# A change to a kernel

A Trainium2 kernel in raw Bass. Each change is traced through the code before it is run; then its result is given, and at the end why.

## The inputs

From the reference program:

~~~python
D_MODEL = 1024
BATCH = 1
SEQ = 256
DEPTH = 2
HEAD_DIM = 64
POOL_WINDOWS = (2, 4, 8, 16)
POOL_GROUPS = 4
POOL_GROUP_DIM = 64
POOL_WIDTH = POOL_GROUPS * POOL_GROUP_DIM
DIFF_HEADS = 4
DIFF_V_DIM = 2 * HEAD_DIM
DIFF_QK_WIDTH = DIFF_HEADS * 2 * HEAD_DIM
DIFF_WIDTH = DIFF_HEADS * DIFF_V_DIM
SB_HEADS = 4
SB_WIDTH = SB_HEADS * HEAD_DIM
FOX_HEADS = 4
FOX_WIDTH = FOX_HEADS * HEAD_DIM
N_BRANCHES = 4
BRANCH_WIDTHS = (POOL_WIDTH, DIFF_WIDTH, SB_WIDTH, FOX_WIDTH)
MIX_WIDTH = POOL_WIDTH + DIFF_WIDTH + SB_WIDTH + FOX_WIDTH
IN_SPLITS = (POOL_WIDTH,
             DIFF_QK_WIDTH, DIFF_QK_WIDTH, DIFF_WIDTH,
             SB_WIDTH, SB_WIDTH, SB_WIDTH,
             FOX_WIDTH, FOX_WIDTH, FOX_WIDTH, FOX_HEADS,
             N_BRANCHES * D_MODEL)
D_IN = sum(IN_SPLITS)
D_FF = -(-(8 * D_MODEL) // (3 * 256)) * 256
Q_BLOCK = 128
ROPE_THETA = 10000.0
NORM_EPS = 1e-6
kernel_name = 'hybrid_gated_parallel_mixers'
_drawn_inputs = setup_inputs
def setup_inputs(seed: int = 0) -> dict:
    key = jax.random.key(seed)
    ks = jax.random.split(key, 22)
    branch_row_scale = jnp.concatenate(
        [jnp.full((w,), w ** -0.5, jnp.float32) for w in BRANCH_WIDTHS])[:, None]
    return {
        'x': _normal(ks[0], (BATCH, SEQ, D_MODEL), 1.0),
        'attn_norm': 1.0 + _normal(ks[1], (DEPTH, D_MODEL), 0.02),
        'ffn_norm': 1.0 + _normal(ks[2], (DEPTH, D_MODEL), 0.02),
        'w_in': _normal(ks[3], (DEPTH, D_MODEL, D_IN), D_MODEL ** -0.5),
        'b_gate': _normal(ks[4], (DEPTH, N_BRANCHES, D_MODEL), 0.1),
        'b_forget': 3.0 + _normal(ks[5], (DEPTH, FOX_HEADS), 0.5),
        'pool_w': _normal(ks[6], (DEPTH, POOL_GROUPS, POOL_GROUP_DIM, POOL_GROUP_DIM), POOL_GROUP_DIM ** -0.5),
        'pool_scale': 1.0 + _normal(ks[7], (DEPTH, POOL_WIDTH), 0.02),
        'diff_q_norm': 1.0 + _normal(ks[8], (DEPTH, HEAD_DIM), 0.02),
        'diff_k_norm': 1.0 + _normal(ks[9], (DEPTH, HEAD_DIM), 0.02),
        'diff_subln': 1.0 + _normal(ks[10], (DEPTH, DIFF_V_DIM), 0.02),
        'lam_q1': _normal(ks[11], (DEPTH, HEAD_DIM), 0.1),
        'lam_k1': _normal(ks[12], (DEPTH, HEAD_DIM), 0.1),
        'lam_q2': _normal(ks[13], (DEPTH, HEAD_DIM), 0.1),
        'lam_k2': _normal(ks[14], (DEPTH, HEAD_DIM), 0.1),
        'fox_q_norm': 1.0 + _normal(ks[15], (DEPTH, HEAD_DIM), 0.02),
        'fox_k_norm': 1.0 + _normal(ks[16], (DEPTH, HEAD_DIM), 0.02),
        'w_branch': _normal(ks[17], (DEPTH, MIX_WIDTH, D_MODEL), 1.0) * branch_row_scale,
        'w_out': _normal(ks[18], (DEPTH, D_MODEL, D_MODEL), D_MODEL ** -0.5),
        'w_ffn_up': _normal(ks[19], (DEPTH, D_MODEL, 2 * D_FF), D_MODEL ** -0.5),
        'w_ffn_down': _normal(ks[20], (DEPTH, D_FF, D_MODEL), D_FF ** -0.5),
    }
def setup_inputs(seed=0):
    import zlib
    import numpy as np
    out = dict(_drawn_inputs(seed))
    spreads = {}
    factors = {'ffn_norm': 3.148,
     'pool_scale': 4.962,
     'diff_q_norm': 5.343,
     'diff_k_norm': 5.142,
     'diff_subln': 5.259,
     'lam_q1': 2.732,
     'lam_q2': 2.81,
     'lam_k2': 2.675,
     'fox_q_norm': 8.0,
     'fox_k_norm': 8.0}
    for name, (base, spread) in spreads.items():
        noise = np.random.default_rng([zlib.crc32(name.encode()), seed]).standard_normal(out[name].shape)
        drawn = base * np.exp(spread * noise) if base else spread * noise
        out[name] = __import__('jax').numpy.asarray(drawn.astype(out[name].dtype))
    for name, factor in factors.items():
        out[name] = (out[name] * factor).astype(out[name].dtype)
    return out
~~~

## The kernel

This version passes the check below. Parts that the changes do not touch are left out, as marked.

~~~python
import math
from contextlib import ExitStack
import numpy as np
import concourse.bass as bass
from concourse import mybir
F32 = mybir.dt.float32
F32R = mybir.dt.float32r
BF16 = mybir.dt.bfloat16
I32 = mybir.dt.int32
ALU = mybir.AluOpType
ACT = mybir.ActivationFunctionType
AX_X = mybir.AxisListType.X
P = 128
TT = 2
SEQ = TT * P
DEPTH = 2
D = 1024
# ... lines 18 to 23 left out
OFF = dict(u=0, dq=256, dk=768, dv=1280, sq=1792, sv=2304, fk=2816, f=3328, gate=3332)
# ... lines 25 to 29 left out
ITEMS = [
    ("dq", "w_in", [(OFF["dq"], 512)], KD),
# ... lines 32 to 72 left out
for _u, (_n, _k) in enumerate(UNITS):
    FIRST.setdefault(ITEMS[_n][0], _u)
LAST = {ITEMS[_n][0]: _u for _u, (_n, _k) in enumerate(UNITS)}
GROUPS = {FIRST["dq"]: 4, LAST[("out", 1)] - 3: 4, FIRST[("ffg", 0)]: 4, U - 4: 4}
# ... lines 77 to 88 left out
def timetable(*entries):
    table = {}
    for slot, stage, *args in entries:
        table.setdefault(slot, []).append((stage, *args))
# ... lines 93 to 106 left out
PE_NEXT = ("tr_norm", "attn", 0, 0)
QK_BANKS = {"dq": "TO", "dk": "AB"}
def stage_parts(stage, *args):
    if stage == "tr_norm":
        which, t, b = args
        return [((stage, which, t, b), "ABTO"[2 * t + b])]
    if stage == "tr_qk":
        return [((stage, args[0], t), QK_BANKS[args[0]][t]) for t in range(TT)]
    if stage == "tr_ss":
        return [((stage, t), "TO"[t]) for t in range(TT)]
    if stage in ("cum", "pool_a", "pool_b", "tr_forget"):
        return [((stage,), "T")]
    if stage == "sb_scores":
        return [((stage, args[0]), "AB")]
    if stage == "sb_out":
        return [((stage, args[0]), "O")]
    if stage == "scores":
        kind, h = args
        return [((stage, kind, h), "AB")]
    if stage == "pv":
        return [((stage, *args), "T" if args == ["fox", 1] else "O")]
    if stage == "tr_merged":
        return [((stage, args[0], t), ("AB", "TO")[args[0]][t]) for t in range(TT)]
    raise ValueError(stage)
STAGE_EVENTS = [e for e, _ in stage_parts(*PE_NEXT)]
for _u in range(U):
    for _s in PE_TIMETABLE.get(_u, []) + PE_MID.get(_u, []):
        STAGE_EVENTS += [e for e, _ in stage_parts(*_s)]
QUAD = 32
NQUAD = P // QUAD
FF_BLOCKS = [4] * NPAIR + [2]
FF_DONE = [FIRST[("ffu", _p)] + 4 for _p in range(NPAIR)] + [LAST["fflast"] + 1]
# ... lines 139 to 154 stand in the diff
        SPREAD_AT.setdefault(_u + AHEAD + _a, []).append((("act", _p), _a))
EARLY = [name for g, size in GROUPS.items() for name, last in LAST.items() if g <= last < g + size]
MIXING_ACT = [
    (4, "qk_norm", "dq"), (8, "ss"), (10, "ss_evac"), (11, "lambda_sums"), (14, "qk_norm", "dk"), (14, "sb_breaks", 0),
    (19, "svfq"), (20, "sb_breaks", 1), (21, "fkfv"), (23, "qk_evac", "dq"), (24, "qk_evac", "dk"), (25, "dv"),
    (26, "sb_evac", 0), (27, "softmax", "diff", 0), (30, "pf"), (30, "fox_forget"), (31, "sb_evac", 1),
    (32, "softmax", "diff", 1), (34, "probs_evac", "diff", 0), (36, "softmax", "diff", 2), (37, "forget_evac"),
    (38, "softmax", "diff", 3), (39, "fox_evac", "fq"), (39, "fox_evac", "fk"), (41, "probs_evac", "diff", 1),
    (42, "probs_evac", "diff", 2), (42, "softmax", "fox", 0), (44, "probs_evac", "diff", 3), (46, "pool_evac_a"),
    (46, "sigmoid", 0, 0), (48, "softmax", "fox", 1), (48, "sigmoid", 0, 1), (48, "sigmoid", 1, 0), (48, "sigmoid", 1, 1),
    (49, "pool_evac_b"), (53, "sigmoid", 2, 1), (53, "sigmoid", 2, 0), (55, "diff_evac", 1), (55, "diff_evac", 0),
    (56, "pv_evac", "fox", 0), (56, "pv_evac", "fox", 1), (60, "sigmoid", 3, 0), (61, "sigmoid", 3, 1), (69, "merged_evac", 0),
    (72, "merged_evac", 1)]
MIXING_DVE = [
    (3, "qk_sums", "dq"), (5, "row_mean"), (5, "qk_norm", "dq"), (7, "lambda_sums"), (7, "ss_evac"), (10, "lambdas"),
    (14, "qk_norm", "dk"), (16, "turn", "dq"), (19, "sb_weights", 0), (19, "sb_turn", 0), (22, "sb_weights", 1),
    (22, "sb_turn", 1), (23, "qk_evac", "dq"), (24, "qk_evac", "dk"), (25, "maxima", "diff", 0), (26, "sb_evac", 0),
    (27, "softmax", "diff", 0), (27, "probs_turn", "diff", 0), (29, "pf"), (29, "fox_norm"), (29, "fox_forget"),
    (30, "maxima", "diff", 1), (31, "sb_evac", 1), (32, "softmax", "diff", 1), (32, "probs_turn", "diff", 1), (32, "gate", 0),
    (32, "cum_evac"), (33, "maxima", "diff", 2), (33, "turn", "fox"), (36, "pv_evac", "diff", 0), (36, "gate", 1),
    (37, "softmax", "diff", 2), (37, "probs_turn", "diff", 2), (37, "maxima", "diff", 3), (39, "softmax", "diff", 3),
    (39, "probs_turn", "diff", 3), (39, "fox_evac", "fq"), (39, "fox_evac", "fk"), (40, "gate", 2), (41, "pv_evac", "diff", 1),
    (41, "maxima", "fox", 0), (41, "pv_evac", "diff", 2), (41, "softmax", "fox", 0), (41, "probs_turn", "fox", 0),
    (44, "gate", 3), (45, "pv_evac", "diff", 3), (46, "diff_norm"), (46, "turn", "diff"), (47, "maxima", "fox", 1),
    (48, "softmax", "fox", 1), (48, "probs_turn", "fox", 1), (49, "gate", 4), (49, "pool_evac_b"), (52, "gate", 5),
    (55, "diff_evac", 1), (55, "diff_evac", 0), (56, "gate", 6), (57, "pv_evac", "fox", 0), (57, "pv_evac", "fox", 1),
    (60, "gate", 7), (69, "merged_evac", 0), (71, "merged_evac", 1)]
def evacuations(mixing, *branches):
    norms = [(0, "residual", "down", 1, 1), (0, "gain", "attn", 1, 1),
             (0, "norm_evac", "attn", 0, 0), (0, "norm_evac", "attn", 0, 1), (0, "squares", "attn", 0),
             (1, "norm_evac", "attn", 1, 0), (1, "norm_evac", "attn", 1, 1), (1, "squares", "attn", 1)]
    ffn = [(F0 - 3, "residual", "out", 0, 0), (F0 - 3, "gain", "ffn", 0, 0),
# ... lines 187 to 223 left out
def constant_blocks():
# ... lines 225 to 249 left out
    return {n: np.ascontiguousarray(b, dtype=np.float32) for n, b in blocks.items()}
def build(nc, x, attn_norm, ffn_norm, w_in, b_gate, w_branch, w_out, w_ffn_up, w_ffn_down, consts, params, turned_x, out):
    cblocks = constant_blocks()
    ccol, ncol = {}, 0
    for name, block in cblocks.items():
# ... lines 255 to 258 left out
    with ExitStack() as ctx:
        def sb(name, shape, dt=F32, stack=ctx, align=32):
# ... lines 261 to 263 left out
        def signal(name, events, more=0):
            events = list(events)
            semaphore = ctx.enter_context(nc.semaphore(name))
            event_order[id(semaphore)] = {e: i + 1 for i, e in enumerate(events)}
            more_in_first[id(semaphore)] = more
            assert len(event_order[id(semaphore)]) == len(events)
            return semaphore
        def nth(semaphore, layer, event):
            order_in_layer = event_order[id(semaphore)]
            if layer == 0 and event in first_norm:
                return first_norm[event]
            return layer * len(order_in_layer) + order_in_layer[event] + more_in_first[id(semaphore)]
# ... lines 276 to 309 left out
        qT = {"dq": queries, "dk": keys, "fq": queries, "fk": keys}
# ... lines 311 to 325 left out
        probs_room = sb("probs_room", [P, 1152], F32, mixing)
# ... lines 327 to 337 left out
        def xn(which, t):
            at, width = {"dq": (2048, 512), "dk": (0, 512), "fq": (512, 256), "fk": (768, 256), "fox": (512, 512)}[which]
# ... lines 340 to 351 left out
        def quads(words):
            return words.rearrange("p (g t k q) -> p g t k q", g=NQUAD, t=TT, k=4)
# ... lines 354 to 357 left out
        def turning(stage):
            kind = stage if isinstance(stage, str) else stage[0]
            blocks = FF_BLOCKS[stage[1]] if kind == "act" else 4
            return (*{"act": normed_place, "dq": unused, "diff": late, "merged": late}.get(kind, early), blocks)
# ... lines 362 to 369 left out
        def probs_blocks(job):
            return probs_spread[job].rearrange("p (g i k q) -> p i k g q", g=NQUAD, i=1 if job[0] == "diff" else 2, k=3)
        def spread_columns(stage, t, blocks):
            return turning(stage)[1][:, :, t, blocks[0]:blocks[1], :].rearrange("p g k q -> p k g q")
        def by_quads(part, blocks, t):
            return part[:, blocks[0]:blocks[1], t * P:(t + 1) * P].rearrange("p k (g q) -> p k g q", g=NQUAD)
# ... lines 376 to 411 left out
        squares = signal("squares", [(w, t) for w in ("dq", "dk", "fq", "fk") for t in range(TT)])
        normed = signal("normed", [(w, t) for w in ("dq", "dk", "fox") for t in range(TT)])
        rotated = signal("rotated", [(w, t) for w in ("dq", "dk", "fq", "fk") for t in range(TT)])
# ... lines 415 to 420 left out
        turned = [(w, t) for w in ("dq", "dk") for t in range(TT)] + ["fq", "fk"]
        qkT_ready = signal("qkT_ready", turned)
        forgetsT_ready = signal("forgetsT_ready", ["both"])
        qkT_hi = signal("qkT_hi", turned)
        sT_hi = signal("sT_hi", range(TT))
        ss_staged = signal("ss_staged", range(TT))
        sT_ready = signal("sT_ready", range(TT))
        sb_broken = signal("sb_broken", range(2))
        sb_w = signal("sb_w", range(2))
        v_ready = signal("v_ready", [(v, t) for v in ("sv", "fv", "dv") for t in range(TT)])
        jobs = JOBS
        maxed = signal("maxed", jobs)
        exped = signal("exped", jobs)
        probs_ready = signal("probs_ready", jobs)
        probsT_ready = signal("probsT_ready", range(4))
        o_d_ready = signal("o_d_ready", range(4))
        o_sq = signal("o_sq", ["squares"])
        o_normed = signal("o_normed", ["normed"])
        lam_exp = signal("lam_exp", ["exp"])
        lam_sum = signal("lam_sum", ["sum", "lam"])
        gate_ready = signal("gate_ready", [(g, t) for g in range(8) for t in range(TT)])
        gate_open = signal("gate_open", [(n, t) for n in range(4) for t in range(TT)])
        gated = signal("gated", [(j, n, t) for j in range(2) for n in range(4) for t in range(TT)])
        summed = signal("summed", [(j, n) for j in range(2) for n in (1, 2)])
        merged_ready = signal("merged_ready", [(j, t) for j in range(2) for t in range(TT)])
        x_out = signal("x_out", [(t, j) for t in range(TT) for j in range(2)])
        x_down = signal("x_down", [(t, j) for t in range(TT) for j in range(2)])
        sumsq = {w: signal(f"sumsq_{w}", [(t, j) for t in range(TT) for j in range(2)]) for w in ("attn", "ffn")}
        hn_ready = {w: signal(f"hn_ready_{w}", [(t, j) for t in range(TT) for j in range(2)], -2 * TT if w == "attn" else 0) for w in ("attn", "ffn")}
        y_ready = {w: signal(f"y_ready_{w}", ["y"]) for w in ("attn", "ffn")}
        ff_sig = signal("ff_sig", [(p, t) for p in range(NPAIR + 1) for t in range(TT)])
        ff_gated = signal("ff_gated", [(p, t) for p in range(NPAIR + 1) for t in range(TT)])
        ff_ready = signal("ff_ready", [(p, t) for p in range(NPAIR + 1) for t in range(TT)])
        turned_stages = list(TURN_AT) + [("act", p) for p in range(NPAIR + 1)]
# ... lines 455 to 462 stand in the diff
        dram_rows = {stage: nc.dram_tensor(f"rows_{stage}", (NQUAD, QUAD, NQUAD, 2 * D // 8), F32, kind="Internal").ap() for stage in BY_DRAM}
        dram_probs = {(kind, h): nc.dram_tensor(f"probs_{kind}{h}", (NQUAD, QUAD, NQUAD, (1 if kind == "diff" else 2) * 96), F32, kind="Internal").ap()
# ... lines 465 to 471 stand in the diff
            engine.wait_ge(probs_back, 16 * NQUAD * nth(probs_back, layer, job))
        def rows_to_dram(engine, layer, stage):
            if layer:
# ... lines 475 to 486 stand in the diff
            engine.wait_ge(probs_turned, nth(probs_turned, layer, job))
            engine.dma_start(dram_probs[job].rearrange("a r b x -> (a r) b x"),
                             probs_turning[job].rearrange("p (b x) -> p b x", b=NQUAD)).then_inc(probs_out, 16)
# ... lines 490 to 495 stand in the diff
                engine.wait_ge(stage_done, nth(stage_done, layer, ("pv", "diff", 3)))
            engine.wait_ge(probs_out, 16 * nth(probs_out, layer, job))
            for b in range(NQUAD):
                engine.dma_start(probs_spread[job][b * QUAD:(b + 1) * QUAD, :].rearrange("p (a x) -> p a x", a=NQUAD),
                                 dram_probs[job][:, :, b, :].rearrange("a r x -> r a x")).then_inc(probs_back, 16)
        def wait_item(engine, layer, name, t):
            if t == 0 and name in EARLY:
                engine.wait_ge(early_done, nth(early_done, layer, name))
            else:
                engine.wait_ge(unit_done, nth(unit_done, layer, LAST[name]))
        def released_by(name, t):
            return {
                "dq": (normed, ("dq", t)), "pf": (u_ready, t), "dk": (normed, ("dk", t)), "ss": (ss_staged, t),
                "svfq": (squares, ("fq", t)), "fkfv": (squares, ("fk", t)), "dv": (v_ready, ("dv", t)),
                "gate": (gate_ready, (name[1], t)), "branch": (gated, (*name[1:], t)),
                "out": (x_out, (t, name[1])), "down": (x_down, (t, name[1])),
                "ffg": (ff_gated, (name[1], t)), "ffu": (ff_ready, (name[1], t)), "fflast": (ff_ready, (NPAIR, t)),
            }[name if isinstance(name, str) else name[0]]
        block = ctx.enter_context(nc.Block())
        @block.sync
        def _(sp):
            filled = [0] * RAW
            def load_unit(g):
                layer, u = divmod(g, U)
                n, k = UNITS[u]
                name, matrix, columns, _ = ITEMS[n]
                if g >= RAW:
                    sp.wait_ge(lo_ready, nth(lo_ready, *divmod(g - RAW, U)))
                rows = weights[matrix][layer, k * P:(k + 2) * P, :].rearrange("(k p) n -> p k n", p=P)
                at = 0
                for c0, w in columns:
                    sp.dma_start(raw[:, g % RAW, :, at:at + w], rows[:, :, c0:c0 + w]).then_inc(raw_loaded[g % RAW], 16)
                    at += w
                    filled[g % RAW] += 16
            def load_parameters(layer):
                sp.dma_start(parameters[:, :], params[layer]).then_inc(params_loaded, 16)
            def load_turned_x(e):
                part = slice(KD + e * 2 * SEQ, KD + (e + 1) * 2 * SEQ)
                sp.dma_start(wide[:, 0, part], turned_x[:, part]).then_inc(turned_x_loaded[e], 16)
            def load_x(t):
                sp.dma_start(x_sb[:, t, :], x[0, t * P:(t + 1) * P, :]).then_inc(x_loaded[t], 16)
            sp.dma_start(wide[:, 0, 0:KD + SEQ], turned_x[:, 0:KD + SEQ]).then_inc(first_x_loaded[0], 16)
            sp.dma_start(wide[:, 0, KD + SEQ:KD + 2 * SEQ], turned_x[:, KD + SEQ:KD + 2 * SEQ]).then_inc(first_x_loaded[1], 16)
            load_turned_x(1)
            tiles = w_in[0, 2 * P:4 * P, OFF["dq"]:OFF["dq"] + NC].rearrange("(k p) n -> k p n", p=P)
            sp.dma_start(raw[:, 1, 0, :], tiles[0]).then_inc(first_tile_loaded[1], 16)
            sp.dma_start(raw[:, 1, 1, :], tiles[1]).then_inc(raw_loaded[1], 16)
            for u in range(2):
                filled[u] += 16
            for g in range(2, 4):
                load_turned_x(g)
                load_unit(g)
            load_unit(4)
            load_unit(5)
            sp.wait_ge(fills_ready, 1)
            for layer in range(DEPTH):
                for u in range(U):
                    if u in BIAS_AT:
                        g = BIAS_AT.index(u)
                        if g >= 2:
                            sp.wait_ge(gate_ready, nth(gate_ready, layer, (g - 2, 1)))
                        elif layer:
                            sp.wait_ge(gate_ready, nth(gate_ready, layer - 1, (6 + g, 1)))
                        sp.dma_start(bias[:, g % 2, :], b_gate[layer, g // 2, (g % 2) * NC:(g % 2 + 1) * NC]
                                     .partition_broadcast(P)).then_inc(bias_loaded[g % 2], 16)
                    if u == O0 + 5:
                        sp.wait_ge(summed, nth(summed, layer, (1, 1)))
                        sp.dma_start(gain_row["ffn"], ffn_norm[layer].partition_broadcast(P)) \
                            .then_inc(gain_loaded["ffn"], 16)
                        if layer + 1 < DEPTH:
                            sp.dma_start(gain_row["attn"], attn_norm[layer + 1].partition_broadcast(P)) \
                                .then_inc(gain_loaded["attn"], 16)
                    if layer + 1 < DEPTH and u == F0 + 8:
                        sp.wait_ge(gated, nth(gated, layer, (1, 3, 1)))
                        load_parameters(layer + 1)
# ... lines 571 to 582 stand in the diff
                            continue
                        if a == "back":
                            rows_from_dram(sp, layer, stage)
                            continue
                        sp.wait_ge(block_turned, nth(block_turned, layer, stage))
                        for b in range(NQUAD):
                            sp.dma_start(spread[b * QUAD:(b + 1) * QUAD, a, :, 0:blocks, :],
                                         turned[a * QUAD:(a + 1) * QUAD, b, :, 0:blocks, :]).then_inc(block_spread, 16)
                    if layer == 0:
                        if u == 2:
                            for t in range(TT):
                                load_x(t)
                        if u == 3:
                            sp.dma_start(con[:, 0:first_band], consts[:, 0:first_band]).then_inc(consts_loaded, 16)
                        if u == 14:
                            sp.dma_start(con[:, first_band:ncol], consts[:, first_band:ncol]).then_inc(bands_loaded, 16)
                        if u == 4:
                            load_parameters(0)
            for t, j in ((0, 0), (0, 1), (1, 0)):
                half = slice(j * NC, (j + 1) * NC)
                sp.wait_ge(x_down, nth(x_down, DEPTH - 1, (t, j)))
                sp.dma_start(out[0, t * P:(t + 1) * P, half], x_sb[:, t, half]).then_inc(stored, 16)
            sp.wait_ge(last_sum, 1)
            sp.dma_start(out[0, P:SEQ, D - NC:D - NC // 2], x_sb[:, 1, D - NC:D - NC // 2]).then_inc(stored, 16)
            sp.wait_ge(stored, 16 * 5)
        @block.gpsimd
        def _(pool):
            steps = [0]
            def count_step():
                steps[0] += 1
                return steps[0]
            pool.memset(forget_rows[:, :], 0.0).then_inc(pool_step, 1)
# ... lines 615 to 621 left out
            half = HD // 2
            for layer in range(DEPTH):
                pool.wait_ge(params_loaded, 16 * (layer + 1))
                pool.tensor_scalar(gains[:, 0:3:2, :], gains[:, 0:3:2, :], HD ** -0.5, None, ALU.mult).then_inc(pool_step, 1)
                pool.wait_ge(pool_step, count_step())
                for i in range(2):
                    g = gains[:, i:i + 1, :].broadcast_to([P, TT, HD])
                    pool.tensor_tensor(ropeA[:, i, :, :], cos, g, ALU.mult)
                    pool.tensor_tensor(ropeB[:, i, :, 0:half], sin[:, :, 0:half], g[:, :, half:HD], ALU.mult)
                    last = pool.tensor_tensor(ropeB[:, i, :, half:HD], sin[:, :, half:HD], g[:, :, 0:half], ALU.mult)
                last.then_inc(tables_ready, 1)
                pool.wait_ge(tables_ready, nth(tables_ready, layer, "rope"))
                def rotate(which, t):
                    i = ("dq", "dk").index(which)
                    pool.wait_ge(normed, nth(normed, layer, (which, t)))
                    x = xn(which, t).rearrange("p (h d) -> p h d", d=HD)
                    ta = scratch(t, TA).rearrange("p (h d) -> p h d", d=HD)
                    tb = scratch(t, TB).rearrange("p (h d) -> p h d", d=HD)
                    pool.tensor_tensor(ta, x, ropeA[:, i, t:t + 1, :].broadcast_to([P, 8, HD]), ALU.mult)
                    pool.tensor_tensor(tb[:, :, 0:half], x[:, :, half:HD],
                                       ropeB[:, i, t:t + 1, 0:half].broadcast_to([P, 8, half]), ALU.mult)
                    pool.tensor_tensor(tb[:, :, half:HD], x[:, :, 0:half],
                                       ropeB[:, i, t:t + 1, half:HD].broadcast_to([P, 8, half]), ALU.mult) \
                                           .then_inc(pool_step, 1)
                    pool.wait_ge(pool_step, count_step())
                    pool.tensor_tensor(x, ta, tb, ALU.add).then_inc(rotated, 1)
                def fox_gain(which, t):
                    i = 2 + ("fq", "fk").index(which)
                    pool.wait_ge(normed, nth(normed, layer, ("fox", t)))
                    pool.tensor_tensor(
                        foxes[which][:, t, :].rearrange("p (h d) -> p h d", d=HD), xn(which, t).rearrange("p (h d) -> p h d", d=HD),
                        gains[:, i:i + 1, :].broadcast_to([P, 4, HD]), ALU.mult).then_inc(rotated, 1)
# ... lines 654 to 667 stand in the diff
                            pool.wait_ge(gated, nth(gated, layer, (j, n, t)))
                            m = merged(t)[:, j * NC:(j + 1) * NC]
                            ins = pool.tensor_tensor(m, m, wide[:, t, n * D + j * NC:n * D + (j + 1) * NC], ALU.add)
                            if n == 3:
                                ins.then_inc(merged_ready, 1)
                            elif t == 1:
                                ins.then_inc(summed, 1)
                                pool.wait_ge(summed, nth(summed, layer, (j, n)))
        @block.scalar
        def _(act):
            steps = [0]
            def count_step():
                steps[0] += 1
                return steps[0]
            loaded = [0] * RAW
            def split_hi(g):
                layer, u = divmod(g, U)
                width = sum(w for _, w in ITEMS[UNITS[u][0]][2])
                loaded[g % RAW] += 16 * len(ITEMS[UNITS[u][0]][2])
                act.wait_ge(raw_loaded[g % RAW], loaded[g % RAW])
                if g >= RING:
                    act.wait_ge(unit_done, nth(unit_done, *divmod(g - RING, U)))
                act.activation(w_hi[:, g % RING, :, 0:width], raw[:, g % RAW, :, 0:width], ACT.Copy).then_inc(hi_ready, 1)
            def lhs_part(layer, event, dst, src, scale=None):
                ins = act.activation(dst, src, ACT.Copy) if scale is None else act.activation(dst, src, ACT.Copy, scale=scale)
                ins.then_inc(lhs_hi, 1)
            def row_squares(layer, which, t):
                for j in range(2):
                    if which == "ffn":
                        act.wait_ge(x_out, nth(x_out, layer, (t, j)))
                    elif layer:
                        act.wait_ge(x_down, nth(x_down, layer - 1, (t, j)))
# ... lines 700 to 735 left out
            def qk_evac(layer, which):
                if which in TURN_AT:
                    wait_spread(act, layer, which)
                for t in range(TT):
                    if which in TURN_AT:
                        src = spread_columns(which, t, (0, 4))
                    else:
                        act.wait_ge(stage_done, nth(stage_done, layer, ("tr_qk", which, t)))
                        src = bank[QK_BANKS[which][t]].rearrange("p (h g q) -> p h g q", h=4, g=NQUAD)
# ... lines 745 to 764 left out
            def dv(layer):
                act.wait_ge(probs_out, 16 * nth(probs_out, layer, ("sb", 0)))
# ... lines 767 to 775 left out
            def sb_breaks(layer, pair):
                act.wait_ge(stage_done, nth(stage_done, layer, ("sb_scores", pair)))
                if pair:
                    act.wait_ge(probs_turned, nth(probs_turned, layer, ("sb", pair - 1)))
                act.activation(stays[:, :, :], bankAB[:, :, 0:384], ACT.Sigmoid, scale=-1.0)
                act.activation(breaks[:, :, :], bankAB[:, :, 0:384], ACT.Sigmoid).then_inc(sb_broken, 1)
            def sb_evac(layer, pair):
                act.wait_ge(stage_done, nth(stage_done, layer, ("sb_out", pair)))
                lhs_part(layer, ("sb", pair), oT[0][:, 6 + pair, :], bank["O"][:, 0:SEQ])
# ... lines 785 to 809 left out
            def probs_evac(layer, kind, h):
# ... lines 811 to 814 left out
                act.activation(probsT[:, h % 2, :].rearrange("p (k g q) -> p k g q", k=3, g=NQUAD), probs_blocks((kind, h))[:, 0, :, :, :],
# ... lines 816 to 860 left out
            act.dma_start(raw[:, 0, 0, :], w_in[0, 0:P, OFF["dq"]:OFF["dq"] + NC]).then_inc(first_tile_loaded[0], 16)
            act.dma_start(raw[:, 0, 1, :], w_in[0, P:2 * P, OFF["dq"]:OFF["dq"] + NC]).then_inc(raw_loaded[0], 16)
# ... lines 863 to 876 left out
            for g in range(DEPTH * U):
                layer, u = divmod(g, U)
                for stage, *args in ACT_TIMETABLE.get(u, ()):
                    if g < 2 and stage in ("norm_evac", "gain", "squares") or (stage, *args) == NORM_AHEAD:
                        continue
# ... lines 882 to 894 left out
        def _(vec):
# ... lines 896 to 972 left out
            def head_norm(layer, which):
                heads, n = 8, TT * 8
                if which != "dq":
# ... lines 976 to 981 left out
                rsqrt(n + TT if which == "dq" else n)
# ... lines 983 to 987 left out
                if which == "dq":
# ... lines 989 to 1011 left out
                vec.wait_ge(forget_ln, nth(forget_ln, layer, "ln"))
                vec.scalar_tensor_tensor(out=fg[:, 4, :], in0=fg[:, 0, :], scalar=0.0, in1=fg[:, 3, :],
                                         op0=ALU.max, op1=ALU.add).then_inc(forget_out, 1)
            def lambdas(layer):
                vec.wait_ge(lam_exp, nth(lam_exp, layer, "exp"))
                vec.tensor_tensor(neglam, lam_e[:, 1:2], lam_e[:, 0:1], ALU.subtract).then_inc(vec_step, 1)
                vec.wait_ge(vec_step, count_step())
                vec.tensor_tensor(neglam, neglam, c("lam")[:, layer:layer + 1], ALU.subtract).then_inc(lam_sum, 1)
                vec.tensor_tensor(gsub, subln, c("one_minus_lam")[:, layer:layer + 1], ALU.mult).then_inc(vec_step, 1)
                vec.wait_ge(vec_step, count_step())
            def cum_evac(layer):
                vec.wait_ge(stage_done, nth(stage_done, layer, ("cum",)))
                cumulated = bank["T"][:, 0:8].rearrange("p (t h) -> p t h", t=TT)
                high, low = (forgets["fq"][:, :, :, i] for i in range(2))
                vec.tensor_copy(high.bitcast(F32R), cumulated).then_inc(vec_step, 1)
                vec.wait_ge(vec_step, count_step())
                vec.tensor_tensor(low.bitcast(F32R), cumulated, high, ALU.subtract).then_inc(vec_step, 1)
                vec.wait_ge(vec_step, count_step())
                vec.tensor_scalar(forgets["fk"][:, :, :, 2:4], forgets["fq"][:, :, :, 0:2], -1.0, None, ALU.mult) \
                    .then_inc(forget_out, 1)
            def pool_evac_b(layer):
                vec.wait_ge(lhs_hi, nth(lhs_hi, layer, ("pool", 1)))
                for pr in range(2):
                    lhs_rest(layer, ("pool", pr), oT[1][:, pr, :], bank["T"][:, pr * SEQ:(pr + 1) * SEQ], oT[0][:, pr, :],
                             psc[:, pr:pr + 1])
            def sb_weights(layer, pair):
                vec.wait_ge(sb_broken, nth(sb_broken, layer, pair))
                for i in range(2):
                    for part in (stays[:, i, 383:P:-1], stays[:, i, P - 1:0:-1]):
                        last = vec.tensor_tensor_scan(part, part, part, 1.0, op0=ALU.mult, op1=ALU.min)
                last.then_inc(vec_step, 1)
                vec.wait_ge(vec_step, count_step())
                vec.tensor_tensor(breaks[:, :, 0:383], breaks[:, :, 0:383], stays[:, :, 1:384], ALU.mult).then_inc(sb_w, 1)
# ... lines 1045 to 1051 stand in the diff
                last.then_inc(probs_turned, 1)
            def qk_evac(layer, which):
                for t in range(TT):
                    vec.wait_ge(qkT_hi, nth(qkT_hi, layer, (which, t)))
                    high, low = (by_quads(part, (0, 4), t) for part in qT[which])
                    if which in TURN_AT:
                        src = spread_columns(which, t, (0, 4))
                    else:
                        src = bank[QK_BANKS[which][t]].rearrange("p (h g q) -> p h g q", h=4, g=NQUAD)
                    vec.tensor_tensor(low, src, high.bitcast(F32), ALU.subtract).then_inc(qkT_ready, 1)
            def fox_evac(layer, which):
                vec.wait_ge(qkT_hi, nth(qkT_hi, layer, which))
                at = 2 * ("fq", "fk").index(which)
                for t in range(TT):
                    high, low = (by_quads(part, (0, 2), t) for part in qT[which])
                    last = vec.tensor_tensor(low, spread_columns("fox", t, (at, at + 2)), high.bitcast(F32), ALU.subtract)
                last.then_inc(qkT_ready, 1)
            def ss_evac(layer):
                for t in range(TT):
                    vec.wait_ge(sT_hi, nth(sT_hi, layer, t))
                    src = bank["TO"[t]].rearrange("p (k q) -> p k q", k=4)
                    high, low = (part[:, :, t * P:(t + 1) * P] for part in sT)
                    vec.scalar_tensor_tensor(out=low[:, 0:2, :], in0=src[:, 0:2, :], scalar=HD ** -0.5,
                                             in1=high[:, 0:2, :].bitcast(F32), op0=ALU.mult, op1=ALU.subtract)
                    vec.tensor_tensor(low[:, 2:4, :], src[:, 2:4, :], high[:, 2:4, :].bitcast(F32),
                                      ALU.subtract).then_inc(sT_ready, 1)
            def sb_evac(layer, pair):
                lhs_rest(layer, ("sb", pair), oT[1][:, 6 + pair, :], bank["O"][:, 0:SEQ], oT[0][:, 6 + pair, :])
            def maxima(layer, kind, h):
                vec.wait_ge(stage_done, nth(stage_done, layer, ("scores", kind, h)))
                mx = row_max[:, :]
                vec.reduce_max(mx[:, 0:2], bankAB[:, :, P:P + SEQ], AX_X)
                vec.reduce_max(mx[:, 2:4], bankAB[:, :, 0:P], AX_X).then_inc(vec_step, 1)
# ... lines 1085 to 1107 left out
                        vec.tensor_scalar(probs_of["fox"][i][:, P:P + SEQ], expd[:, i, P:P + SEQ], r[:, i:i + 1], None, ALU.mult)
                        last = vec.tensor_scalar(probs_of["fox"][i][:, 0:P], expd[:, i, 0:P],
                                                 r[:, 2 + i:3 + i], None, ALU.mult)
# ... lines 1111 to 1139 left out
            def gate(layer, g):
                if g == 1:
                    vec.wait_ge(rotated, nth(rotated, layer, ("fk", 1)))
                if g == 6:
                    vec.wait_ge(probs_out, 16 * nth(probs_out, layer, ("fox", 1)))
                    vec.wait_ge(stage_done, nth(stage_done, layer, ("pv", "fox", 0)))
                if g == 2:
                    vec.wait_ge(qkT_ready, nth(qkT_ready, layer, "fk"))
# ... lines 1148 to 1179 left out
            def turn_blocks(layer, stage, ready, event, source):
                vec.wait_ge(ready, nth(ready, layer, event))
                turned, _, blocks = turning(stage)
                for t in range(TT):
                    last = vec.transpose(turned[:, :, t, 0:blocks, :].rearrange("p g k q -> p k g q"),
                                         source(t).rearrange("p (k g q) -> p k g q", g=NQUAD, q=QUAD))
                last.then_inc(block_turned, 1)
            def turn(layer, stage):
                if stage == "dq":
                    turn_blocks(layer, stage, *(rotated, ("dq", 1)), lambda t: xn("dq", t))
# ... lines 1190 to 1193 left out
            def probs_turn(layer, kind, h):
                vec.wait_ge(probs_ready, nth(probs_ready, layer, (kind, h)))
                if (kind, h) not in jobs[:2]:
                    vec.wait_ge(probs_out, 16 * nth(probs_out, layer, jobs[jobs.index((kind, h)) - (2 if kind == "diff" else 1)]))
                elif layer:
                    vec.wait_ge(probs_out, 16 * nth(probs_out, layer - 1, jobs[-1]))
                n = len(probs_of[kind])
                turned = probs_turning[kind, h].rearrange("p (g i k q) -> p i k g q", g=NQUAD, i=n, k=3)
                for i in range(n):
                    last = vec.transpose(turned[:, i, :, :, :], probs_of[kind][i].rearrange("p (k g q) -> p k g q", g=NQUAD, q=QUAD))
# ... lines 1204 to 1238 left out
            for g in range(DEPTH * U):
# ... lines 1240 to 1246 left out
                for stage, *args in DVE_TIMETABLE.get(u, ()):
                    if g < 2 and stage in ("norm_evac", "gain") or (stage, *args) == NORM_AHEAD:
                        continue
# ... lines 1250 to 1265 left out
        def _(pe):
# ... lines 1267 to 1291 left out
            def tr_qk(layer, which):
                for t in range(TT):
                    pe.wait_ge(rotated, nth(rotated, layer, (which, t)))
                    name = QK_BANKS[which][t]
                    take(name, qkT_ready, layer, (which, t))
# ... lines 1297 to 1314 left out
            def cum(layer):
                pe.wait_ge(forget_out, nth(forget_out, layer, "softplus"))
                take("T", forget_out, layer, "aug")
                sp = fg[:, 4, :]
                pe.matmul(bank["T"][:, 0:8], c("minus_upto"), sp, start=True, stop=False, skip_group_check=True)
                ins = pe.matmul(bank["T"][:, 4:8], c("minus_ones"), sp[:, 0:4], start=False, stop=True, skip_group_check=True)
# ... lines 1321 to 1340 left out
            def sb_scores(layer, pair):
# ... lines 1342 to 1344 left out
                take("AB", sb_broken, layer, pair)
                rows = [slice(i * HD, (i + 1) * HD) for i in range(2)]
                product_pair([(bank["AB"[i]][:, P:P + SEQ], [part[r, pair, P:SEQ] for part in sT],
                               [part[r, 2 + pair, :] for part in sT]) for i, r in enumerate(rows)], True, False)
                product_pair([(bank["AB"[i]][:, 0:P], [part[r, pair, 0:P] for part in sT],
                               [part[r, 2 + pair, 0:P] for part in sT]) for i, r in enumerate(rows)], False, False)
# ... lines 1351 to 1355 left out
            def sb_out(layer, pair):
                wait_probs(pe, layer, ("sb", pair))
                blocks = probs_blocks(("sb", pair))
                pe.wait_ge(v_ready, nth(v_ready, layer, ("sv", 1)))
                take("O", lhs_lo, layer, ("sb", pair))
                for i in range(2):
                    r, h = i * HD, 2 * pair + i
# ... lines 1363 to 1367 left out
            def scores(layer, kind, h):
                pe.wait_ge(masks_ready, 1)
                q, k = ("dq", "dk") if kind == "diff" else ("fq", "fk")
                for event in (("dq", 1), ("dk", 1)) if kind == "diff" else ("fq", "fk"):
                    pe.wait_ge(qkT_ready, nth(qkT_ready, layer, event))
# ... lines 1373 to 1580 left out
def kernel(**inputs):
# ... lines 1582 to 1585 left out
    for name in _INS:
        a = np.ascontiguousarray(inputs[name])
        arrays[f"in_{name}_dram"] = a
        args.append(nc.dram_tensor(f"in_{name}_dram", a.shape, mybir.dt.from_np(a.dtype), kind="ExternalInput").ap())
    consts = np.concatenate(list(constant_blocks().values()), axis=1)
    arrays["consts_dram"] = consts
    args.append(nc.dram_tensor("consts_dram", consts.shape, F32, kind="ExternalInput").ap())
    arrays["params_dram"] = parameter_block(inputs)
    args.append(nc.dram_tensor("params_dram", arrays["params_dram"].shape, F32, kind="ExternalInput").ap())
    arrays["turned_x_dram"] = turned_input(inputs)
    args.append(nc.dram_tensor("turned_x_dram", arrays["turned_x_dram"].shape, F32, kind="ExternalInput").ap())
    args.append(nc.dram_tensor("out_dram", (1, SEQ, D), F32, kind="ExternalOutput").ap())
# ... lines 1598 to 1600 left out
~~~

## The check

Each version is built for the chip and then run in the instruction-level simulator with its race detector on. The run must end, and the outputs must be finite and agree with the reference within bounds. A version can fail by a data race, a semaphore race, a deadlock, NaN or inf, wrong values, a read of memory that it has not written, or a refusal by the build. The simulator fills memory that was never written with NaN and refuses most reads of bytes that still belong to an earlier tile. The race detector takes semaphore waits and drains, with what follows from them, as order. Queue order serves between TensorE's matmuls and transposes, except in the row-tile case below; on another engine it does not order a compute instruction's write after an earlier compute instruction's read, whatever the distance. It also counts as data races, when nothing orders them, two engines on one PSUM bank and 32-partition quadrant, reads included; two matmuls from different row tiles of one tiling mode into one bank and quadrant; and two Pool instructions in which different Q7 cores both read or both write the same 16 partitions, the cores being counted from each operand's start partition. A wait on an engine's compute instruction covers its earlier compute instructions. Most reads of SBUF or PSUM bytes last written under another tensor's name are refused, padding included.

## Change 1, to the kernel above

~~~diff
--- before.py
+++ after.py
@@ -139,16 +139,11 @@
 FF_TURN = [_u + 1 for _u in FF_DONE[:-1]] + [FF_DONE[-1] + 4]
 TURN_AT = {"dq": 16, "fox": 33, "diff": 48}
 SPREAD_AT = {}
-ROWS_AT = {"dq": (20, 20), "fox": (36, 37), "diff": (50, 51)}
-BY_DRAM = tuple(ROWS_AT)
+ROWS_AT = {"dq": (20, 21)}
+BY_DRAM = ("dq", "fox", "diff")
 STICKS = [("sb", pair) for pair in range(2)]
-PROBS_AT = {("sb", 0): (23, 24), ("sb", 1): (26, 27), ("diff", 0): (31, 32), ("diff", 1): (35, 36), ("diff", 2): (40, 41), ("diff", 3): (42, 43), ("fox", 0): (45, 47),
-            ("fox", 1): (51, 52)}
 for _s, _at in ROWS_AT.items():
     for _u, _way in zip(_at, ("out", "back")):
-        SPREAD_AT.setdefault(_u, []).append((_s, _way))
-for _s, _at in PROBS_AT.items():
-    for _u, _way in zip(_at, ("probs_out", "probs_back")):
         SPREAD_AT.setdefault(_u, []).append((_s, _way))
 for _p, _u in enumerate(FF_TURN):
     for _a in range(NQUAD):
@@ -455,8 +450,11 @@
         spread_stages = [s for s in turned_stages if s not in BY_DRAM]
         block_turned = signal("block_turned", turned_stages)
         block_spread = signal("block_spread", spread_stages)
-        rows_out = signal("rows_out", BY_DRAM)
-        rows_back = signal("rows_back", BY_DRAM)
+        sp_rows, pool_rows = tuple(ROWS_AT), ("fox", "diff")
+        sp_out, sp_back = signal("sp_out", sp_rows), signal("sp_back", sp_rows)
+        pool_out, pool_back = signal("pool_out", pool_rows), signal("pool_back", pool_rows)
+        rows_out = {**{stage: sp_out for stage in sp_rows}, **{stage: pool_out for stage in pool_rows}}
+        rows_back = {**{stage: sp_back for stage in sp_rows}, **{stage: pool_back for stage in pool_rows}}
         probs_turned = signal("probs_turned", STICKS + jobs)
         probs_out = signal("probs_out", STICKS + jobs)
         probs_back = signal("probs_back", STICKS + jobs)
@@ -465,7 +463,7 @@
                       for kind, h in STICKS + jobs}
         def wait_spread(engine, layer, stage):
             if stage in BY_DRAM:
-                engine.wait_ge(rows_back, 16 * NQUAD * nth(rows_back, layer, stage))
+                engine.wait_ge(rows_back[stage], 16 * NQUAD * nth(rows_back[stage], layer, stage))
             else:
                 engine.wait_ge(block_spread, 16 * NQUAD * NQUAD * nth(block_spread, layer, stage))
         def wait_probs(engine, layer, job):
@@ -475,12 +473,12 @@
                 wait_spread(engine, layer - 1, stage)
             engine.wait_ge(block_turned, nth(block_turned, layer, stage))
             engine.dma_start(dram_rows[stage].rearrange("a r b x -> (a r) b x"),
-                             turning(stage)[0].rearrange("p b t k q -> p b (t k q)")).then_inc(rows_out, 16)
+                             turning(stage)[0].rearrange("p b t k q -> p b (t k q)")).then_inc(rows_out[stage], 16)
         def rows_from_dram(engine, layer, stage):
-            engine.wait_ge(rows_out, 16 * nth(rows_out, layer, stage))
+            engine.wait_ge(rows_out[stage], 16 * nth(rows_out[stage], layer, stage))
             for b in range(NQUAD):
                 engine.dma_start(turning(stage)[1][b * QUAD:(b + 1) * QUAD, :, :, :, :].rearrange("p a t k q -> p a (t k q)"),
-                                 dram_rows[stage][:, :, b, :].rearrange("a r x -> r a x")).then_inc(rows_back, 16)
+                                 dram_rows[stage][:, :, b, :].rearrange("a r x -> r a x")).then_inc(rows_back[stage], 16)
         def probs_to_dram(engine, layer, job):
             if layer:
                 wait_probs(engine, layer - 1, job)
@@ -490,6 +488,8 @@
         def probs_from_dram(engine, layer, job):
             if job in (("diff", 2), ("diff", 3)):
                 engine.wait_ge(probsT_ready, nth(probsT_ready, layer, job[1] - 2))
+            if job == ("sb", 1):
+                engine.wait_ge(qkT_ready, nth(qkT_ready, layer, ("dq", 1)))
             if job == ("fox", 0):
                 engine.wait_ge(stage_done, nth(stage_done, layer, ("pool_a",)))
             if job == ("fox", 1):
@@ -571,12 +571,6 @@
                     if layer * U + u + RAW < DEPTH * U:
                         load_unit(layer * U + u + RAW)
                     for stage, a in SPREAD_AT.get(u, ()):
-                        if a == "probs_out":
-                            probs_to_dram(sp, layer, stage)
-                            continue
-                        if a == "probs_back":
-                            probs_from_dram(sp, layer, stage)
-                            continue
                         turned, spread, blocks = turning(stage)
                         if a == "out":
                             rows_to_dram(sp, layer, stage)
@@ -654,14 +648,29 @@
                 for which in ("dq", "dk"):
                     for t in range(TT):
                         rotate(which, t)
+                def move_probs(job):
+                    probs_to_dram(pool, layer, job)
+                    probs_from_dram(pool, layer, job)
+                for pair in range(2):
+                    move_probs(("sb", pair))
+                move_probs(("diff", 0))
                 for which in ("fq", "fk"):
                     for t in range(TT):
                         fox_gain(which, t)
+                move_probs(("diff", 1))
+                rows_to_dram(pool, layer, "fox")
+                rows_from_dram(pool, layer, "fox")
+                for h in (2, 3):
+                    move_probs(("diff", h))
+                move_probs(("fox", 0))
                 pool.wait_ge(o_d_ready, nth(o_d_ready, layer, 3))
                 for t in range(TT):
                     last = pool.tensor_tensor(scratch(t, TA).rearrange("p (h d) -> p h d", h=4),
                                               o_d[:, t, :, :], o_d[:, t, :, :], ALU.mult)
                 last.then_inc(o_sq, 1)
+                rows_to_dram(pool, layer, "diff")
+                rows_from_dram(pool, layer, "diff")
+                move_probs(("fox", 1))
                 for j in range(2):
                     for n in range(1, 4):
                         for t in range(TT):
@@ -1045,7 +1054,7 @@
             def sb_turn(layer, pair):
                 vec.wait_ge(sb_w, nth(sb_w, layer, pair))
                 if pair:
-                    vec.wait_ge(rows_out, 16 * nth(rows_out, layer, "dq"))
+                    vec.wait_ge(rows_out["dq"], 16 * nth(rows_out["dq"], layer, "dq"))
                 turned = probs_turning["sb", pair].rearrange("p (g i k q) -> p i k g q", g=NQUAD, i=2, k=3)
                 for i in range(2):
                     last = vec.transpose(turned[:, i, :, :, :], breaks[:, i, :].rearrange("p (k g q) -> p k g q", g=NQUAD, q=QUAD))
~~~

### Trace

1. Hunks in order.
 - `ROWS_AT` keeps only dq, at units (20, 21). `BY_DRAM` stays dq, fox, diff. `PROBS_AT` and its `SPREAD_AT` entries go.
 - `rows_out`/`rows_back` become dicts over four semaphores: `sp_out`, `sp_back` (dq) and `pool_out`, `pool_back` (fox, diff).
 - `wait_spread`, `rows_to_dram` and `rows_from_dram` index those dicts.
 - `probs_from_dram` gains a wait for `("sb", 1)` on `qkT_ready` ("dq", 1).
 - The SP loop loses its two probs branches.
 - Pool gains `move_probs` for eight jobs, plus the fox and diff row moves, between its arithmetic.
 - `sb_turn` takes `rows_out["dq"]`.

2. Row semaphore counts. `sp_out` has one event: "dq" is 1 in layer 0 and 2 in layer 1, giving waits of 16 and 32. `sp_back` gives 64 and 128. `pool_back` has two events: fox 64, diff 128, then 192 and 256. Each back event adds 4 DMAs of 16 and each out event one, so the totals agree. Each semaphore has one issuer. All users of the old names in the printed diff are changed; whether another stands in an omitted line cannot be seen.

3. Are the Pool DMAs legal? They are float32 copies between SBUF and internal DRAM, with no cast and no transpose, issued from Pool. The partition dim is dim 0: `probs_spread[job][b * QUAD:(b + 1) * QUAD, :]` has 32 rows and `"a r x -> r a x"` matches it. Patterns are unchanged; only the issuer moves. No new tensor is named, so no space question arises.

4. Deadlock, first half of layer 0. Pool runs rotate dq and dk, then sb 0, which waits `probs_turned` ("sb", 0) from DVE entry 19. sb 1 waits for DVE 22, whose `sb_turn` waits `rows_out["dq"]`. That comes from SP at unit 20, which waits the dq turn at DVE 16. Its back also waits `qkT_ready` ("dq", 1) from DVE 23, whose ACT half waits the dq rows back, an SP job. Nothing there needs a later Pool item. diff 0 waits DVE 27, which follows `sb_evac` 0 at 26, which needs sb 0 back, issued earlier. `fox_gain` waits normed fox, DVE 29. This closes.

5. Deadlock, second half. diff 1 waits DVE 32, after `sb_evac` 1 at 31, which needs sb 1 back, already issued. Fox rows wait DVE 33. diff 2 waits DVE 37 and `probsT_ready` 0, from the diff 0 evacuation. diff 3 waits DVE 39 and `probsT_ready` 1. ACT reaches `probs_evac` diff 1 after `fox_evac`, which needs the fox rows, already issued. fox 0 waits DVE 41, whose `probs_turn` waits `probs_out` of diff 3, also issued.
 Then fox 0 back waits `pool_a`, ahead of the squares that feed `o_sq`. Could `pool_a` need DVE past `diff_norm` at 46? The PE timetable is left out, but ACT's `pool_evac_a` stands at 46. No printed cycle appears. fox 1 comes after diff rows, with DVE 46 before 48, in order. `gate` 6 waits `probs_out` of fox 1 after that. No cycle is shown.

6. Order inside one `move_probs`. Does the back read DRAM before the out has landed? `probs_from_dram` has `engine.wait_ge(probs_out, 16 * nth(probs_out, layer, job))`. With one out DMA per job, and the next out issued only after that wait, `probs_out` has a single transfer in flight: 16, 32, 48 up to 128. A wait on it cannot be met by another job. This one is clean.

7. Now `probs_back`, the same question. Events are sb 0, sb 1, diff 0 to 3, fox 0, fox 1. PE's `wait_probs` for sb 0 waits `probs_back` >= 64; for sb 1 it is 128; ACT's for diff 0 is 192. Each job issues four DMAs with `.then_inc(probs_back, 16)`. After issuing sb 0's four, Pool goes straight on to `move_probs(("sb", 1))`. Before its four back DMAs Pool passes these waits:
 - `probs_turned` ("sb", 1), from DVE `sb_turn` 1;
 - `qkT_ready` ("dq", 1);
 - `probs_out` >= 32.
 In layer 0 the `wait_probs` in `probs_to_dram` is skipped by `if layer:`; in layer 1 it asks only for layer 0's value.

8. Does any of those waits imply that sb 0's backs have landed? `sb_turn` 1 follows `sb_weights` 1, which needs ACT `sb_breaks` 1 and PE `sb_scores` 1. ACT `sb_breaks` 1 waits `probs_turned` sb 0, the turn and not the back. `sb_turn` 1 itself waits dq rows out. `qkT_ready` ("dq", 1) stands at DVE 23 and comes from dq's `spread_columns`, fed by `sp_back`. The consumers of sb 0's back are `sb_out` 0 and then `sb_evac` 0 at DVE 26, later in DVE's list. Whether PE places `sb_out` 0 ahead of `sb_scores` 1 is not printed; with `sb_breaks` 1 at ACT 20 and `sb_evac` 0 at 26, that is unlikely. So none of the DVE events traced here orders sb 1's increments after sb 0's.

9. The consequence. If sb 1's increments can come while sb 0's 64 are still coming, `probs_back` >= 64 can be met by, say, 60 from sb 0 and 4 from sb 1. The Trainium skill's DMA page says that two DMAs in flight sharing one semaphore let a wait pass before the first has landed, and that the same queue does not order completions. Pool's program order alone does not order these increments. PE would then read `probs_blocks(("sb", 0))` early.

10. Is the next pair better? diff 0's back waits DVE 27, after `sb_evac` 0 at 26, so sb 0 is consumed. Yet sb 1's consumer is DVE 31, after `probs_turn` diff 0. So the DVE waits do not keep diff 0's increments behind sb 1's either. diff 1's back waits DVE 32; diff 0's back is read at ACT 34, so no DVE wait closes diff 0's wait for 192 either. diff 2 waits `probsT_ready` 0, which closes diff 0, though not diff 1. diff 3 waits `probsT_ready` 1.

11. What did the removed lines supply? On SP, sb 1's back stood at unit 27, after `load_unit(27 + RAW)` with its `lo_ready` wait for unit 27. That chained it to DVE, ACT and PE progress. How far DVE's low split runs ahead is in omitted lines, so the strength of the old order cannot be settled. The new text replaces it, for sb 1 alone, by the `qkT_ready` wait, which closes reuse of dq's spread bytes, not the count.

12. Data order elsewhere. diff 2 and 3 wait for the readers of 0 and 1, and fox 1 waits for pv diff 3. The fox row back writes `early`'s spread sooner than SP's unit 37 did; its overlaps stand in omitted lines. The diff rows come after Pool's own squares and after DVE's turn, which needs `o_sq`.

13. Weighing. Counts, legality and queue cycles hold as far as printed. The first weakness met is `probs_back`: one semaphore, perhaps two jobs' DMAs in flight and waits at intermediate values, in sb 0/sb 1 and again in sb 1/diff 0. The forecast is a semaphore race at PE's wait for sb 0, with any early read of `probs_spread` following from it. The doubt is how much order the omitted PE lines add.

Verdict before the run: it fails with a semaphore race (chance of passing: 40 in 100).

### Result

The version passed the check. It also gave the right result on a Trainium2 chip.

## Why change 1 passed

A near version failed with a data race:

~~~text
RaceCondition: Single-core race (core 0)
WRITE(probs_room) without proper synchronization with prior op READ(probs_room) which is DVE instruction #105, but this WRITE is only synchronized with DVE instructions through #103. The current op is SDMA packets on SWDGE queue 0 (qPoolDynamic) engines 0,1,2,3,4,5,6,7,8,9,10,11,12,13,14,15 (#6 on engine 0).
Prior Instruction I-2824 : DVE TensorTensor wait:S[qkT_hi]>=1 out=[dt.float32r@queries_lo_set:[[1024, 128], [256, 4], [1, 128]]] in=[dt.float32@probs_room_set:[[1152, 128], [32, 4], [256, 4], [1, 32]], dt.float32@queries_hi_set:[[1024, 128], [256, 4], [1, 128]]] op=AluOpType.subtract  update:S[qkT_ready]++1
[cut]
~~~

From that version to this one:

~~~diff
--- before.py
+++ after.py
@@ -489,4 +489,6 @@
             if job in (("diff", 2), ("diff", 3)):
                 engine.wait_ge(probsT_ready, nth(probsT_ready, layer, job[1] - 2))
+            if job == ("sb", 1):
+                engine.wait_ge(qkT_ready, nth(qkT_ready, layer, ("dq", 1)))
             if job == ("fox", 0):
                 engine.wait_ge(stage_done, nth(stage_done, layer, ("pool_a",)))
~~~

The place that nearly broke is the back move of `("sb", 1)`. It writes `probs_spread[job]`, and the near version's message places such a write in `probs_room`. The read it collided with is a DVE subtract into `queries_lo` that waits `qkT_hi` and updates `qkT_ready`: `qk_evac` for dq, reading `spread_columns("dq", ...)`, also in `probs_room`.

In that run the Pool-issued write was ordered with DVE only through #103, while the read was #105. Likely the known order came from `sb_turn` 1 (entry 22, `probs_turned`), which stands before `("qk_evac", "dq")` at 23. Pool reaches this move right after that turn. The added `engine.wait_ge(qkT_ready, nth(qkT_ready, layer, ("dq", 1)))` waits for the second dq subtract, and a wait on an engine's compute instruction covers its earlier compute instructions. It covers the ACT half too: the DVE subtract waits `qkT_hi` for each t.

The deciding rule, from the task's check and the message: a DMA's write after a compute engine's earlier read needs waits or explicit drains that order it after that read. In the first kernel SP issued this move at unit 27, after `load_unit`'s `lo_ready` wait; that this protected it is likely, not shown.

As to why shared `probs_back` raised no semaphore race: the waits that Pool passes before the `("sb", 1)` backs are on DVE and DMA events, and the one on `probs_out`, for an out DMA issued on the same queue after the `("sb", 0)` backs, is likely what orders the two groups.

The trace in hindsight. Steps 7 to 10 and 13 made the forecast, and the run did not bear it out, neither for sb 0 and sb 1 nor for the later pairs that step 10 added. Step 8 asked whether anything orders `("sb", 1)`'s backs after `("sb", 0)`'s, and called one sufficient order (`sb_out` 0 ahead) "unlikely" from timetable positions. That was an assumption: those positions rank stages on ACT and DVE, and say nothing of PE's order or of which waits the detector can prove. The same shared counter and thresholds stood in the passing kernel, where the four-DMA groups of successive jobs counted on it too; the trace never compared the two in full.

Step 11 named the right line, "closes reuse of dq's spread bytes", but in passing. It should have been the main test: `("qk_evac", "dq")` at DVE 23 comes after `("sb_turn", 1)` at 22, so the `probs_turned` wait cannot cover that read, and the new wait does. Step 12 left the earlier fox write open without naming a reader to test.

Step 4 also says that the ACT half of dq's evacuation waits the dq rows back, which is correct and harmless.

To carry over. When a DMA that refills a shared buffer moves to another queue, list the last readers of those bytes and check that a wait reaches past each one, save an earlier packet's read in the writer's own ring, since a wait on an earlier instruction of the reader's engine does not cover it.
